# RMS-norm statistics: the two four-row partial sums are joined on the vector side before one set of ones-matmuls

A Trainium2 kernel in raw Bass, reviewed for correctness before it was run.

## The reference

~~~python
import math
import jax, jax.numpy as jnp
from jax import lax
import numpy as np
D_MODEL = 1024
BATCH = 1
SEQ = 1024
DEPTH = 1
DEC_BATCH = 8
DEC_SEQ = 8
PAST_LEN = 8192
PAGE_SIZE = 128
D_MIX = D_MODEL
RG_WIDTH = D_MIX // 2
RG_HEADS = 8
RG_HEAD_DIM = RG_WIDTH // RG_HEADS
CONV_WIDTH = 4
RG_C = 8.0
GLA_WIDTH = D_MIX - RG_WIDTH
GLA_HEADS = 4
GLA_DV = GLA_WIDTH // GLA_HEADS
GLA_DK = GLA_DV // 2
GLA_KEY_WIDTH = GLA_HEADS * GLA_DK
GLA_GATE_RANK = 16
GLA_GATE_NORMALIZER = 16.0
GLA_CHUNK = 32
D_FF = 2816
N_MEM = 256
XA_HEADS = 4
XA_HEAD_DIM = D_MODEL // XA_HEADS
EPS = 1e-6
OFF_RG_X = 0
OFF_RG_Y = OFF_RG_X + RG_WIDTH
OFF_Q = OFF_RG_Y + RG_WIDTH
OFF_K = OFF_Q + GLA_KEY_WIDTH
OFF_V = OFF_K + GLA_KEY_WIDTH
OFF_G = OFF_V + GLA_WIDTH
OFF_A = OFF_G + GLA_WIDTH
D_IN = OFF_A + GLA_GATE_RANK
kernel_name = "hymba_rglru_gla_macaron_memxattn_step"
def rmsnorm(x, g):
    xf = x.astype(jnp.float32)
    xf = xf * lax.rsqrt(jnp.mean(xf * xf, axis=-1, keepdims=True) + EPS)
    return xf.astype(x.dtype) * g
def swiglu_ffn(x, g, w_gate, w_up, w_down):
    h = rmsnorm(x, g)
    return (jax.nn.silu(h @ w_gate) * (h @ w_up)) @ w_down
def causal_dwconv(xb, buf, w, b):
    T = xb.shape[1]
    xp = jnp.concatenate([buf, xb], axis=1)
    y = b + xp[:, 0:T] * w[0]
    for j in range(1, CONV_WIDTH):
        y = y + xp[:, j:j + T] * w[j]
    return y, xp[:, -(CONV_WIDTH - 1):]
def rglru(xc, h0, w_a, b_a, w_x, b_x, lam):
    B, T, _ = xc.shape
    xh = xc.reshape(B, T, RG_HEADS, RG_HEAD_DIM)
    r = jax.nn.sigmoid(jnp.einsum('bthi,hij->bthj', xh, w_a) + b_a).reshape(B, T, RG_WIDTH)
    i = jax.nn.sigmoid(jnp.einsum('bthi,hij->bthj', xh, w_x) + b_x).reshape(B, T, RG_WIDTH)
    log_a = -RG_C * jax.nn.softplus(-lam.astype(jnp.float32)) * r.astype(jnp.float32)
    a = jnp.exp(log_a)
    mult = jnp.sqrt(-jnp.expm1(2.0 * log_a))
    u = mult * (i * xc).astype(jnp.float32)
    u = u.at[:, 0].add(a[:, 0] * h0.astype(jnp.float32))
    def combine(lhs, rhs):
        return (lhs[0] * rhs[0], rhs[0] * lhs[1] + rhs[1])
    _, hs = lax.associative_scan(combine, (a, u), axis=1)
    return hs, hs[:, -1]
def gla_chunked(q, k, v, log_a, S0):
    B, T, H, DK = q.shape
    DV = v.shape[-1]
    C = math.gcd(T, GLA_CHUNK)
    n = T // C
    def to_chunks(t):
        return t.reshape(B, n, C, H, t.shape[-1]).swapaxes(0, 1)
    mask = jnp.tril(jnp.ones((C, C), dtype=bool))
    def step(S, inp):
        qc, kc, vc, lac = inp
        b = jnp.cumsum(lac, axis=1)
        b_last = b[:, -1]
        qt = qc * jnp.exp(b)
        kt = kc * jnp.exp(-b)
        attn = jnp.where(mask, jnp.einsum('bihk,bjhk->bhij', qt, kt), 0.0)
        o = jnp.einsum('bihk,bhkv->bihv', qt, S) + jnp.einsum('bhij,bjhv->bihv', attn, vc)
        kd = kc * jnp.exp(b_last[:, None] - b)
        S = jnp.exp(b_last)[..., None] * S + jnp.einsum('bjhk,bjhv->bhkv', kd, vc)
        return S, o
    S, o = lax.scan(step, S0, (to_chunks(q), to_chunks(k), to_chunks(v), to_chunks(log_a)))
    return o.swapaxes(0, 1).reshape(B, T, H, DV), S
def memory_kv(mem, mem_norm, w_ck, w_cv):
    B = mem.shape[0]
    m = rmsnorm(mem, mem_norm)
    k = (m @ w_ck).reshape(B, N_MEM, XA_HEADS, XA_HEAD_DIM)
    v = (m @ w_cv).reshape(B, N_MEM, XA_HEADS, XA_HEAD_DIM)
    return k, v
def cross_attend(x, mem_k, mem_v, g, w_cq, w_co):
    B, T, _ = x.shape
    q = (rmsnorm(x, g) @ w_cq).reshape(B, T, XA_HEADS, XA_HEAD_DIM)
    s = jnp.einsum('bthd,bmhd->bhtm', q, mem_k).astype(jnp.float32) * (XA_HEAD_DIM ** -0.5)
    pr = jax.nn.softmax(s, axis=-1).astype(mem_v.dtype)
    o = jnp.einsum('bhtm,bmhd->bthd', pr, mem_v).reshape(B, T, D_MODEL)
    return o @ w_co
def token_mixer(h, conv_buf, rg_h0, gla_S0, p):
    B, T, _ = h.shape
    pin = h @ p['w_in']
    xb = pin[..., OFF_RG_X:OFF_RG_Y]
    yb = pin[..., OFF_RG_Y:OFF_Q]
    q = pin[..., OFF_Q:OFF_K].reshape(B, T, GLA_HEADS, GLA_DK)
    k = pin[..., OFF_K:OFF_V].reshape(B, T, GLA_HEADS, GLA_DK)
    v = pin[..., OFF_V:OFF_G].reshape(B, T, GLA_HEADS, GLA_DV)
    g = pin[..., OFF_G:OFF_A]
    a_low = pin[..., OFF_A:D_IN]
    xc, new_conv = causal_dwconv(xb, conv_buf, p['conv_w'], p['conv_b'])
    hs, rg_h = rglru(xc, rg_h0, p['rg_w_a'], p['rg_b_a'], p['rg_w_x'], p['rg_b_x'], p['rg_lambda'])
    rg_out = rmsnorm(hs.astype(h.dtype) * jax.nn.gelu(yb), p['rg_out_norm'])
    z = (a_low @ p['gla_w_a2'] + p['gla_b_a2']).astype(jnp.float32)
    log_a = (jax.nn.log_sigmoid(z) / GLA_GATE_NORMALIZER).reshape(B, T, GLA_HEADS, GLA_DK)
    o, S = gla_chunked(q.astype(jnp.float32) * (GLA_DK ** -0.5), k.astype(jnp.float32),
                       v.astype(jnp.float32), log_a, gla_S0.astype(jnp.float32))
    gla_out = rmsnorm(o.astype(h.dtype), p['gla_out_norm']).reshape(B, T, GLA_WIDTH) * jax.nn.silu(g)
    out = jnp.concatenate([rg_out, gla_out], axis=-1) @ p['w_out']
    return out, new_conv, rg_h.astype(h.dtype), S.astype(h.dtype)
def decoder_layer(x, mem_k, mem_v, conv_buf, rg_h0, gla_S0, p):
    x = x + 0.5 * swiglu_ffn(x, p['ffn1_norm'], p['ffn1_w_gate'], p['ffn1_w_up'], p['ffn1_w_down'])
    mix, new_conv, new_h, new_S = token_mixer(rmsnorm(x, p['mix_norm']), conv_buf, rg_h0, gla_S0, p)
    x = x + mix
    x = x + cross_attend(x, mem_k, mem_v, p['xattn_norm'], p['w_cq'], p['w_co'])
    x = x + 0.5 * swiglu_ffn(x, p['ffn2_norm'], p['ffn2_w_gate'], p['ffn2_w_up'], p['ffn2_w_down'])
    return x, new_conv, new_h, new_S
def setup_inputs(seed: int = 0) -> dict:
    key = jax.random.key(seed)
    ks = iter(jax.random.split(key, 48))
    f32 = jnp.float32
    def nrm(shape, scale):
        return jax.random.normal(next(ks), shape, f32) * scale
    def gain(n):
        return 1.0 + nrm((n,), 0.02)
    u = jax.random.uniform(next(ks), (RG_WIDTH,), f32, 0.9, 0.999)
    rg_lambda = jnp.log(u) - jnp.log1p(-u)
    return {
        "x_prompt": nrm((BATCH, SEQ, D_MODEL), 1.0),
        "x_sample": nrm((DEC_BATCH, DEC_SEQ, D_MODEL), 1.0),
        "cache_mem_k": nrm((DEC_BATCH, N_MEM, XA_HEADS, XA_HEAD_DIM), 1.0),
        "cache_mem_v": nrm((DEC_BATCH, N_MEM, XA_HEADS, XA_HEAD_DIM), 1.0),
        "state_conv": nrm((DEC_BATCH, CONV_WIDTH - 1, RG_WIDTH), 1.0),
        "state_rglru": nrm((DEC_BATCH, RG_WIDTH), 0.5),
        "state_gla": nrm((DEC_BATCH, GLA_HEADS, GLA_DK, GLA_DV), 0.5),
        "mem_prompt": nrm((BATCH, N_MEM, D_MODEL), 1.0),
        "ffn1_norm": gain(D_MODEL),
        "ffn1_w_gate": nrm((D_MODEL, D_FF), D_MODEL ** -0.5),
        "ffn1_w_up": nrm((D_MODEL, D_FF), D_MODEL ** -0.5),
        "ffn1_w_down": nrm((D_FF, D_MODEL), D_FF ** -0.5),
        "mix_norm": gain(D_MODEL),
        "w_in": nrm((D_MODEL, D_IN), D_MODEL ** -0.5),
        "conv_w": nrm((CONV_WIDTH, RG_WIDTH), CONV_WIDTH ** -0.5),
        "conv_b": nrm((RG_WIDTH,), 0.01),
        "rg_w_a": nrm((RG_HEADS, RG_HEAD_DIM, RG_HEAD_DIM), RG_HEAD_DIM ** -0.5),
        "rg_b_a": nrm((RG_HEADS, RG_HEAD_DIM), 0.01),
        "rg_w_x": nrm((RG_HEADS, RG_HEAD_DIM, RG_HEAD_DIM), RG_HEAD_DIM ** -0.5),
        "rg_b_x": nrm((RG_HEADS, RG_HEAD_DIM), 0.01),
        "rg_lambda": rg_lambda,
        "rg_out_norm": gain(RG_WIDTH),
        "gla_w_a2": nrm((GLA_GATE_RANK, GLA_KEY_WIDTH), GLA_GATE_RANK ** -0.5),
        "gla_b_a2": nrm((GLA_KEY_WIDTH,), 0.01),
        "gla_out_norm": gain(GLA_DV),
        "w_out": nrm((D_MIX, D_MODEL), D_MIX ** -0.5),
        "xattn_norm": gain(D_MODEL),
        "mem_norm": gain(D_MODEL),
        "w_cq": nrm((D_MODEL, D_MODEL), D_MODEL ** -0.5),
        "w_ck": nrm((D_MODEL, D_MODEL), D_MODEL ** -0.5),
        "w_cv": nrm((D_MODEL, D_MODEL), D_MODEL ** -0.5),
        "w_co": nrm((D_MODEL, D_MODEL), D_MODEL ** -0.5),
        "ffn2_norm": gain(D_MODEL),
        "ffn2_w_gate": nrm((D_MODEL, D_FF), D_MODEL ** -0.5),
        "ffn2_w_up": nrm((D_MODEL, D_FF), D_MODEL ** -0.5),
        "ffn2_w_down": nrm((D_FF, D_MODEL), D_FF ** -0.5),
        "final_norm": gain(D_MODEL),
    }
def reference(x_prompt, x_sample, cache_mem_k, cache_mem_v, state_conv, state_rglru, state_gla,
              mem_prompt, ffn1_norm, ffn1_w_gate, ffn1_w_up, ffn1_w_down, mix_norm, w_in,
              conv_w, conv_b, rg_w_a, rg_b_a, rg_w_x, rg_b_x, rg_lambda, rg_out_norm,
              gla_w_a2, gla_b_a2, gla_out_norm, w_out, xattn_norm, mem_norm, w_cq, w_ck, w_cv,
              w_co, ffn2_norm, ffn2_w_gate, ffn2_w_up, ffn2_w_down, final_norm):
    p = dict(ffn1_norm=ffn1_norm, ffn1_w_gate=ffn1_w_gate, ffn1_w_up=ffn1_w_up,
             ffn1_w_down=ffn1_w_down, mix_norm=mix_norm, w_in=w_in, conv_w=conv_w,
             conv_b=conv_b, rg_w_a=rg_w_a, rg_b_a=rg_b_a, rg_w_x=rg_w_x, rg_b_x=rg_b_x,
             rg_lambda=rg_lambda, rg_out_norm=rg_out_norm, gla_w_a2=gla_w_a2,
             gla_b_a2=gla_b_a2, gla_out_norm=gla_out_norm, w_out=w_out,
             xattn_norm=xattn_norm, w_cq=w_cq, w_co=w_co, ffn2_norm=ffn2_norm,
             ffn2_w_gate=ffn2_w_gate, ffn2_w_up=ffn2_w_up, ffn2_w_down=ffn2_w_down)
    dt = x_prompt.dtype
    Bp = x_prompt.shape[0]
    mem_k_p, mem_v_p = memory_kv(mem_prompt, mem_norm, w_ck, w_cv)
    xp = x_prompt
    conv_p = jnp.zeros((Bp, CONV_WIDTH - 1, RG_WIDTH), dt)
    h_p = jnp.zeros((Bp, RG_WIDTH), dt)
    S_p = jnp.zeros((Bp, GLA_HEADS, GLA_DK, GLA_DV), dt)
    for _ in range(DEPTH):
        xp, conv_p, h_p, S_p = decoder_layer(xp, mem_k_p, mem_v_p, conv_p, h_p, S_p, p)
    y_prompt = rmsnorm(xp, final_norm)
    xs = x_sample
    conv_s, h_s, S_s = state_conv, state_rglru, state_gla
    for _ in range(DEPTH):
        xs, conv_s, h_s, S_s = decoder_layer(xs, cache_mem_k, cache_mem_v, conv_s, h_s, S_s, p)
    y_sample = rmsnorm(xs, final_norm)
    return (y_prompt, y_sample, mem_k_p, mem_v_p, conv_p, h_p, S_p, conv_s, h_s, S_s)
_drawn_inputs = setup_inputs
def setup_inputs(seed=0):
    import zlib
    import numpy as np
    out = dict(_drawn_inputs(seed))
    spreads = {}
    factors = {'ffn1_norm': 4.962,
     'rg_b_a': 8.0,
     'rg_b_x': 8.0,
     'rg_out_norm': 5.089,
     'gla_b_a2': 8.0,
     'gla_out_norm': 8.0,
     'xattn_norm': 8.0,
     'mem_norm': 3.099,
     'ffn2_norm': 8.0,
     'final_norm': 2.683}
    for name, (base, spread) in spreads.items():
        noise = np.random.default_rng([zlib.crc32(name.encode()), seed]).standard_normal(out[name].shape)
        drawn = base * np.exp(spread * noise) if base else spread * noise
        out[name] = __import__('jax').numpy.asarray(drawn.astype(out[name].dtype))
    for name, factor in factors.items():
        out[name] = (out[name] * factor).astype(out[name].dtype)
    return out
~~~

## The kernel before

This version passed the check below.

Parts that the change does not touch are left out, as marked.

~~~python
from contextlib import ExitStack
import concourse.bass as bass
from concourse import mybir
P = 128
D = 1024
KT = D // P
FF = 2816
FT = FF // P
SEQ, NSEQ, TS = 1024, 8, 8
SAMPLE = NSEQ * TS
TOK = SEQ + SAMPLE
MEM = 256
HEADS = 4
RANK = 16
CH = 32
EPS = 1e-6
OFFS = [0, 384, 768]
NS = [384, 384, 320]
NMAX = 384
NPROMPT = [384, 384, 256]
TT = NMAX // P
F32 = mybir.dt.float32
F32R = mybir.dt.float32r
ALU = mybir.AluOpType
ACT = mybir.ActivationFunctionType
AX = mybir.AxisListType
GAINS = {"ffn1": 0, "mix": 8, "mem": 16, "xan": 24, "ffn2": 32, "fin": 40}
V_RGO, V_GLO = 48, 52
V_CW, V_CB = 53, 69
V_BA, V_BX, V_LAM, V_BA2 = 73, 77, 81, 85
V_EPS = 87
NV = 88
C_ONES, C_ID, C_ROW, C_M32, C_M8, C_SCAN, C_SCAN2 = 0, 128, 256, 264, 392, 456, 840
NC_A = 256
NCONST = 1160
ITS = FT // 2
FFN_TILES = 6 * ITS
STAGE_TILES = {"rg": (0, 8), "gla": (8, 12), "out": (20, 8), "memk": (28, 8), "memv": (36, 8), "cq": (44, 8), "co": (52, 8)}
STAGES = [("rg", 0), ("gla", 0), ("rg", 1), ("out", 0), ("gla", 1), ("rg", 2), ("out", 1), ("gla", 2),
          ("memk", 0), ("memv", 0), ("out", 2), ("cq", 0), ("co", 0), ("cq", 1), ("co", 1), ("cq", 2), ("co", 2)]
FIRST = {}
# ... lines 42 to 45 left out
MIX_TILES = _t
RING = 4
ROWS = sum(v[1] for v in STAGE_TILES.values())
STAGED = ROWS // (ITS - 1)
# ... lines 50 to 56 left out
GATES = [0, 4, 1, 5, 2, 6, 3, 7]
NORMS = {}
PAIRED = [("ffn1", 0), ("ffn1", 1), ("ffn1", 2), ("mix", 0), ("ffn2", 1), ("ffn2", 2)]
AFTER_XA = [("xan", 1), ("xan", 2), ("ffn2", 0)]
# ... lines 61 to 82 left out
TURN = {}
_used, _filled = [0] * 8, [0] * 8
_next = {0: 0, 4: 0}
def _turn(*key, full=True):
    ring = 0 if key[0] == "sc" or key[1] in ("ffn1", "ffn2") else 4
    if key[:3] in (("st", "ffn2", 0), ("rb", "ffn2", 0)):
# ... lines 89 to 100 left out
BESIDE_MIX = [("mix", 1), ("mix", 2), ("mem", 0)]
# ... lines 102 to 189 left out
def program(nc, a, out):
# ... lines 191 to 193 left out
    with ctx:
# ... lines 195 to 216 left out
        split = nc.dram_tensor("split", [ROWS, P, 2, 1024], F32, kind="Internal").ap()
        yb, q = at("yb", [P, KT, TOK], operands)
        sq_c, q = at("sq_c", [P, 4, NMAX], q)
        sq_d, _ = at("sq_d", [P, 4, NMAX], q)
        a_hi, a_lo = [None] * 3, [None] * 3
        for n in range(3):
            a_hi[n], o = at(f"a_hi{n}", [P, KT, NS[n]], o, F32R)
            a_lo[n], o = at(f"a_lo{n}", [P, KT, NS[n]], o, F32R)
        h_hi, h_lo = [None] * 2, [None] * 2
        frow, _ = at("frow", [P, 4, TOK], o)
        for i in range(2):
            h_hi[i], o = at(f"h_hi{i}", [P, TOK], o, F32R)
            h_lo[i], o = at(f"h_lo{i}", [P, TOK], o, F32R)
        sil, o = at("sil", [P, 2, NMAX], o)
        sq_b, _ = at("sq_b", [P, 4, NMAX], o - 4 * 2 * NMAX)
        hf, o = at("hf", [P, 2, NMAX], o)
        slot = 4096
        hole_hi = ffn_lo - 2 * slot
        hole_lo = ffn_lo + 4 * slot
        hole_raw = ffn_lo + 6 * slot + 4 * slot
        S, _ = at("S", [P, 8, 2, P], hole_hi)
        pt0, _ = at("pt0", [P, 2 * HEADS, P], hole_hi + slot)
        cmix, q = at("cmix", [P, NCONST - NC_A], hole_lo)
        pt1, _ = at("pt1", [P, 2 * HEADS, P], q)
        pt = [pt0, pt1]
        bd, q = at("bd", [P, 8, P], q)
        assert q <= hole_lo + 2 * slot, q - hole_lo - 2 * slot
        pr, _ = at("pr", [P, 2, HEADS, MEM], hole_raw)
        xn_hi_b, q = at("xn_hi_b", [P, KT, NMAX], ffn_end, F32R)
        xn_lo_b, q = at("xn_lo_b", [P, KT, NMAX], q, F32R)
        assert q <= operands
        pts, q = at("pts", [P, NSEQ, 2, P], ffn_end)
        prs, q = at("prs", [P, NSEQ, MEM], q)
        assert q <= operands
        xm_hi, q = at("xm_hi", [P, KT, MEM], ffn_end, F32R)
        xm_lo, q = at("xm_lo", [P, KT, MEM], q, F32R)
        memx, q = at("memx", [P, KT, MEM], q)
        assert q <= operands
        o = operands
        xn_hi, o = at("xn_hi", [P, KT, NMAX], o, F32R)
        xn_lo, o2 = at("xn_lo", [P, KT, NMAX], o, F32R)
        xh, xl = [xn_hi, xn_hi_b, xn_hi], [xn_lo, xn_lo_b, xn_lo]
        xq_h, xq_l = [xn_hi_b, xn_hi, xn_hi_b], [xn_lo_b, xn_lo, xn_lo_b]
        kc_b, q = at("kc_b", [P, 3, 2 * D], operands)
        assert q <= o2
        o = o2
        mo_hi, o2 = at("mo_hi", [P, KT, NMAX], o, F32R)
        B, _ = at("B", [P, 2, NMAX], o)
        I, _ = at("I", [P, 4, NMAX], o + 4 * 4 * NMAX)
        o = o2
        mo_lo, o2 = at("mo_lo", [P, KT, NMAX], o, F32R)
        Z, q = at("Z", [P, 2, NMAX], o)
        E_, _ = at("E_", [P, 2, NMAX], q)
        T_, _ = at("T_", [P, 4, NMAX], o + 4 * 4 * NMAX)
        osb, _ = at("osb", [P, 4, NMAX], o + 4 * 4 * NMAX)
        qa, _ = at("qa", [P, KT, NMAX], o)
        o = o2
        conv_rows = o
        xbuf, o = at("xbuf", [P, 4, 3 + NMAX], o)
        xs, o = at("xs", [P, 4, NSEQ, 3 + TS], o)
        ybuf, o = at("ybuf", [P, 4, NMAX], o)
        kmem, o2 = at("kmem", [P, KT, MEM], conv_rows)
        s0, _ = at("s0", [P, NSEQ, 2, P], o2)
        vmem, o2 = at("vmem", [P, 2, D], o2)
        o = max(o, o2)
        behind_memory = o
        al, _ = at("al", [P, NMAX], o)
        gg, o = at("gg", [P, 4, NMAX], o)
        vt, o = at("vt", [P, TT, 4 * P], o)
# ... lines 286 to 306 left out
        ps = ctx.enter_context(nc.psum_tensor("ps", [P, 8, 512], F32))
# ... lines 308 to 310 left out
        def sem(name):
            return ctx.enter_context(nc.semaphore(name))
# ... lines 313 to 341 left out
        def bank(*key):
            return ps[:, TURN[key][0], :]
        def fill_wait(eng, *key):
            b, used, _ = TURN[key]
            if used:
# ... lines 347 to 359 left out
        def norm_source(kind, n, q):
            N = NORMS[kind, n].N
# ... lines 362 to 366 left out
        GATE_UP_STEPS = 6 * ITS
        DOWNS = 3 * KT * ITS
        def wait_source(eng, kind, n):
# ... lines 370 to 375 left out
            elif kind == "glo":
                for t in range(TT):
                    for e in range(2):
                        read_wait(eng, "o", n, t, e)
            elif kind == "mem":
                eng.wait_ge(mem_in, 16)
            elif kind == "xan":
                eng.wait_ge(evicted, FIRST["out", n] + 8)
            elif kind == "ffn2":
                eng.wait_ge(evicted, FIRST["co", n] + 8)
            elif kind == "fin":
                eng.wait_ge(x_added, 2 * DOWNS - 3 * KT + KT * (n + 1))
        def sample_rows(dst, b):
            c = NPROMPT[2] + TS * b
            return dst[:, :, c:c + TS].rearrange("p (h c) t -> p h c t", c=2)
        def sample_cols(q, b):
            v = bank("ot", 2, q)[:, b % 2 * MEM:(b % 2 + 1) * MEM].rearrange("p (c h t) -> p h c t", c=2, h=HEADS)
            return v[:, :, :, TS * (b % 4):TS * (b % 4) + TS]
        def squares(kind, n, q):
            if (kind, n) == ("fin", 2):
                return (sq_c, sq_d)[q]
            return sq_b if q and (kind == "fin" or (kind, n) in (("ffn1", 0), ("ffn1", 1), ("mix", 0), ("ffn2", 1))) else sq
        def pair_rows(kind, n, i):
            if kind == "mix":
                return sq[:, 2 * i % 4:2 * i % 4 + 2, 0:NS[n]]
            return frow[:, 2 * i % 4:2 * i % 4 + 2, TOK - NS[n]:TOK]
        def pair_halves(kind, n, i):
            hi, lo = (xh[n], xl[n]) if kind == "mix" else (a_hi[n], a_lo[n])
            return hi[:, 2 * i:2 * i + 2, 0:NS[n]], lo[:, 2 * i:2 * i + 2, 0:NS[n]]
        def rows_apart(kind, n):
            return kind in ("ffn1", "fin") or kind == "ffn2" and n > 0
        @block.sync
        def _(sp):
            def load_x_half(h, done):
                sp.dma_start(x[:, 4 * h:4 * h + 4, tokens(0)], a["x"].rearrange("(k p) t -> p k t", p=P)[:, 4 * h:4 * h + 4, tokens(0)])\
                  .then_inc(done, 16)
            def load_x(n):
                sp.dma_start(x[:, :, tokens(n)], a["x"].rearrange("(k p) t -> p k t", p=P)[:, :, tokens(n)]).then_inc(x_in[n], 16)
# ... lines 414 to 428 left out
            def ffn_loads(f):
                G, X = f * GATE_UP_STEPS, f * DOWNS
                for k in range(6):
                    if f and k < RING:
                        sp.wait_ge(tile_done, MIX_TILES - RING + k + 1)
                    elif f and k == RING:
                        sp.wait_ge(evicted, MIX_TILES)
# ... lines 436 to 477 left out
            for t in range(MIX_TILES):
# ... lines 479 to 494 left out
                else:
                    sp.wait_ge(tile_done, t - RING + 1)
                sp.dma_start(w_sb[:, :, t % RING, :].bitcast(F32), split[row, :, :, :]).then_inc(raw_in[t % RING], 16)
                if t == FIRST["rg", 2] + 3:
                    sp.dma_start(memx[:, :, :], a["mem"].rearrange("(k p) t -> p k t", p=P)).then_inc(mem_in, 16)
                if t == FIRST["gla", 2] + 11:
                    sp.wait_ge(rg_out, 3)
# ... lines 502 to 524 left out
            for n in range(3):
                sp.wait_ge(normed, NORMS["fin", n].out0 + 1)
                store_y(n, slice(0, 4))
                if n == 2:
# ... lines 529 to 534 left out
        def _(pool):
            def low(slot_, count):
                pool.wait_ge(w_hi, count)
                nc.gpsimd.tensor_tensor(w_lo_sb[:, slot_, :], raw[:, slot_, :], w_hi_sb[:, slot_, :].bitcast(F32), ALU.subtract)\
                  .then_inc(w_lo, 1)
            def stage_low(it, j):
                pool.wait_ge(stage_hi, STAGED * it + j + 1)
                nc.gpsimd.tensor_tensor(st_w[:, j % 3, 1, :], st_raw[:, j % 3, 1, :], st_w[:, j % 3, 0, :].bitcast(F32), ALU.subtract)\
                  .then_inc(stage_lo, 1)
            def ffn(f):
# ... lines 545 to 553 left out
                    for k in range(4):
                        low(k, before + 6 * it + 7 + k)
                    if f == 0:
                        for j in range(3, 6):
                            stage_low(it, j)
                low(4, before + 6 * ITS - 1)
                low(5, before + 6 * ITS)
            halves = [0]
            def norm_sum(kind, n, q, done):
                p = NORMS[kind, n]
                buf = squares(kind, n, q)
                halves[0] += 1
                pool.wait_ge(squared, p.sq0 + q + 1)
                nc.gpsimd.tensor_tensor(buf[:, 0:2, 0:p.N], buf[:, 0:2, 0:p.N], buf[:, 2:4, 0:p.N], ALU.add).then_inc(pool_half, 1)
                pool.wait_ge(pool_half, halves[0])
                nc.gpsimd.tensor_tensor(buf[:, 0, 0:p.N], buf[:, 0, 0:p.N], buf[:, 1, 0:p.N], ALU.add).then_inc(done, 1)
            ffn(0)
            for n in range(2):
                norm_sum("mix", n + 1, 0, summed)
                norm_sum("mix", n + 1, 1, summed)
                norm_sum("rgo", n, 0, summed)
            pool.wait_ge(state_in, 16)
            nc.gpsimd.tensor_copy(xs[:, :, :, 0:3], taps_s[:, :, :, :]).then_inc(taps_in, 1)
            pool.wait_ge(taps_in, 1)
            pool.wait_ge(evicted, FIRST["rg", 2] + 4)
            nc.gpsimd.tensor_copy(taps_s[:, :, :, :], xs[:, :, :, TS:TS + 3]).then_inc(taps_out, 1)
            nc.gpsimd.tensor_copy(taps_p[:, :, :], xbuf[:, :, NPROMPT[2]:NPROMPT[2] + 3]).then_inc(taps_out, 1)
            norm_sum("mem", 0, 0, summed)
            norm_sum("mem", 0, 1, summed)
            norm_sum("rgo", 2, 0, summed)
            for n in range(3):
                norm_sum("xan", n, 0, summed)
                norm_sum("xan", n, 1, summed)
            norm_sum("ffn2", 0, 0, summed)
            norm_sum("ffn2", 0, 1, summed)
            ffn(1)
# ... lines 590 to 593 left out
        def _(act):
# ... lines 595 to 609 left out
            def norm_squares(kind, n, quads=(0, 1)):
                p = NORMS[kind, n]
                for q in quads[:p.quads]:
                    if (kind, n) == ("fin", 2):
                        act.wait_ge(x_added, 2 * DOWNS - KT + 4 * q + 4)
                    elif q == 0:
                        wait_source(act, kind, n)
                    if q == 0:
                        before = [k for k, v in NORMS.items() if v.index == p.index - 1]
                        if before and not rows_apart(*before[0]):
                            act.wait_ge(normed, p.out0)
                    if kind == "ffn1" and n == 0 and q:
                        act.wait_ge(x_half_in, 16)
                    if kind == "fin":
                        if n < 2:
                            act.wait_ge(sq_used, p.sq0 + q - 1)
                        act.wait_ge(hid_done, 2 * GATE_UP_STEPS)
                    elif kind == "mix" and n == 0 and q:
                        act.wait_ge(hid_done, GATE_UP_STEPS)
                    elif kind == "ffn1" and p.sq0 + q < 5:
                        if p.sq0 + q >= 2:
                            act.wait_ge(sq_used, p.sq0 + q - 1)
                    elif p.sq0 + q:
                        act.wait_ge(sq_used, p.sq0 + q)
                    nc.scalar.activation(squares(kind, n, q)[:, :, 0:p.N], norm_source(kind, n, q), ACT.Square).then_inc(squared, 1)
            def norm_root(kind, n):
                p = NORMS[kind, n]
                act.wait_ge(sq_used, p.sq0 + p.quads)
                m = p.groups * p.T
                if p.index >= 2:
                    act.wait_ge(scaled, p.index - 1)
                if kind == "glo":
                    ins = nc.scalar.activation(sq[:, 3, 0:p.N], bank("st", kind, n)[:, 0:p.N], ACT.Sqrt, bias=vec[:, V_EPS:V_EPS + 1],
                                               scale=1.0 / P)
                    release(ins, "st", kind, n)
                    return
                ins = nc.scalar.activation(st[:, p.index % 2, 0, 0:m], bank("st", kind, n)[:, 0:m], ACT.Sqrt, bias=vec[:, V_EPS:V_EPS + 1],
                                           scale=1.0 / (P * p.rows))
                release(ins, "st", kind, n)
            def norm(kind, n):
                norm_squares(kind, n)
# ... lines 651 to 658 left out
            def ffn(f):
                kinds = (("ffn1", "mix"), ("ffn2", "fin"))[f]
                def step(q0, s, first):
# ... lines 662 to 665 left out
                    N = NS[n]
# ... lines 667 to 737 left out
            def rg_gates(n):
                N = NS[n]
# ... lines 740 to 757 left out
            def rg_root(n):
                N = NS[n]
                act.wait_ge(mult_ready, n + 1)
                nc.scalar.activation(T_[:, :, 0:N], T_[:, :, 0:N], ACT.Sqrt).then_inc(root_mult, 1)
            def rg_gelu(n):
                N = NS[n]
                act.wait_ge(evicted, FIRST["rg", n] + 8)
                nc.scalar.activation(ybuf[:, :, 0:N], ybuf[:, :, 0:N], ACT.Gelu_apprx_tanh).then_inc(y_done, 1)
            def gla_act(n):
                N = NS[n]
# ... lines 768 to 772 left out
            def gla_exp(n):
                N = NS[n]
# ... lines 775 to 779 left out
            def gla_gate(n):
                N = NS[n]
# ... lines 782 to 899 left out
        def _(dve):
# ... lines 901 to 905 left out
            def norm_scale(kind, n):
                p = NORMS[kind, n]
                m = p.groups * p.T
                read_wait(dve, "st", kind, n)
                if p.index >= 2:
                    k2, n2 = list(NORMS)[p.index - 2]
                    full_wait(dve, "rb", k2, n2, NORMS[k2, n2].groups - 1)
                if kind == "glo":
                    nc.vector.reciprocal(sq[:, 3, 0:p.N], sq[:, 3, 0:p.N]).then_inc(scaled, 1)
                    return
                nc.vector.reciprocal(st[:, p.index % 2, 1, 0:m], st[:, p.index % 2, 0, 0:m]).then_inc(scaled, 1)
            def norm_sum(kind, n, q):
                p = NORMS[kind, n]
                dve.wait_ge(squared, p.sq0 + q + 1)
                buf = squares(kind, n, q)
                link(nc.vector.tensor_tensor(buf[:, 0:2, 0:p.N], buf[:, 0:2, 0:p.N], buf[:, 2:4, 0:p.N], ALU.add))
                nc.vector.tensor_tensor(buf[:, 0, 0:p.N], buf[:, 0, 0:p.N], buf[:, 1, 0:p.N], ALU.add).then_inc(summed, 1)
            def norm_head(kind, n, sums=(0, 1)):
                p = NORMS[kind, n]
                if p.rows > 1:
                    for q in sums[:p.quads]:
                        norm_sum(kind, n, q)
                norm_scale(kind, n)
            def norm_rows(kind, n, between=None):
                p = NORMS[kind, n]
                N = p.N
                rowbuf = frow[:, :, TOK - N:TOK] if rows_apart(kind, n) else sq[:, :, 0:N]
                gain = {"rgo": V_RGO, "glo": V_GLO}.get(kind) or GAINS[kind]
                for half in range(p.groups * p.rows // 4):
                    for r in range(4):
                        row = 4 * half + r
                        g = row // p.rows
# ... lines 938 to 1016 left out
            def norm_wait_free(kind, n):
                if kind == "mix" and n == 0:
                    dve.wait_ge(gu_done, GATE_UP_STEPS)
                if kind == "mix" and n == 2:
                    dve.wait_ge(tile_done, FIRST["gla", 0] + 12)
                if kind == "mem":
                    dve.wait_ge(tile_done, FIRST["gla", 1] + 12)
                if kind == "xan":
                    dve.wait_ge(tile_done, (FIRST["memv", 0] + 8, FIRST["gla", 2] + 12, FIRST["cq", 0] + 8)[n])
                if kind == "ffn2" and n == 0:
                    dve.wait_ge(tile_done, FIRST["cq", 2] + 8)
            def norm(kind, n):
                norm_head(kind, n)
                norm_wait_free(kind, n)
                norm_rows(kind, n)
            def ffn(f):
                G, X, Q = f * GATE_UP_STEPS, f * DOWNS, 3 * KT
                kinds = (("ffn1", "mix"), ("ffn2", "fin"))[f]
                def body(it, first, last=False):
                    q0 = 6 * it
                    for s in range(6):
                        ft, n = ffn_step(first, s)
                        N = NS[n]
# ... lines 1040 to 1063 left out
                    for n in range(3):
                        def add(m):
                            d = X + Q * it + KT * n + m
                            dve.wait_ge(down_done, d + 1)
                            if f or not first:
                                dve.wait_ge(x_added, d - Q + 1)
                            nc.vector.scalar_tensor_tensor(out=x[:, m, tokens(n)], in0=ps[:, m % 4, 0:NS[n]], scalar=0.5,
                                                           in1=x[:, m, tokens(n)], op0=ALU.mult, op1=ALU.add).then_inc(x_added, 1)
                        if last and n == 1:
                            add(0)
# ... lines 1074 to 1080 left out
                        elif last and n == 2 and f == 0:
                            norm_wait_free("mix", 0)
                            for i in range(4):
                                pair_scale("mix", 0, i)
# ... lines 1085 to 1099 left out
                body(ITS - 1, False, True)
            nc.vector.memset(st[:, 0, 0, 0:1], 1.0).then_inc(sqrt_ready, 1)
            ffn(0)
            def evict(kind, n, j):
                t = FIRST[kind, n] + j
                N = NS[n]
                dve.wait_ge(tile_done, t + 1)
                src = ps[:, t % RING, 0:N]
                if kind == "rg":
# ... lines 1109 to 1132 left out
            def evict_values(n):
                t = FIRST["gla", n]
                dve.wait_ge(tile_done, t + 4)
                for i in range(TT):
                    w = min(P, NS[n] - i * P)
# ... lines 1138 to 1162 left out
            def rg_vec(n, j):
                N, np_ = NS[n], NPROMPT[n]
                if j == 7:
# ... lines 1166 to 1168 left out
                    nc.vector.scalar_tensor_tensor(out=T_[:, :, 0:N], in0=xc[:, :, 0:N], scalar=1.0, in1=T_[:, :, 0:N],
                                                   op0=ALU.add, op1=ALU.mult).then_inc(mult_ready, 1)
                if j == 9:
                    dve.wait_ge(root_mult, n + 1)
# ... lines 1173 to 1191 left out
            def low_rank(n):
                N = NS[n]
# ... lines 1194 to 1196 left out
            def z_vec(n):
                N = NS[n]
# ... lines 1199 to 1256 left out
            dve.wait_ge(const_in, 32)
            nc.vector.tensor_reduce(sel[:, 0:1], ident[:, 0:P:32], AX.X, ALU.add).then_inc(sel_done, 1)
            dve.wait_ge(down_done, DOWNS)
            nc.vector.memset(w_al[:, :, :], 0.0)
# ... lines 1261 to 1263 left out
            dve.wait_ge(lam_done, 1)
            nc.vector.tensor_scalar(rgc[:, 2, :], rgc[:, 1, :], 1.0, None, ALU.add).then_inc(lam_done, 1)
            for j in range(4):
                evict("rg", 0, j)
# ... lines 1268 to 1279 left out
            link(nc.vector.tensor_scalar(rgc[:, 5, :], rgc[:, 3, :], 8.0, None, ALU.mult))
            nc.vector.tensor_scalar(rgc[:, 6, :], rgc[:, 3, :], -8.0, None, ALU.mult).then_inc(lam_done, 1)
            for j in range(4, 8):
                evict("rg", 0, j)
            for n in range(3):
# ... lines 1285 to 1325 left out
                else:
# ... lines 1327 to 1342 left out
                    for half in range(2):
                        t = FIRST["memv", 0] + 4 * half
                        dve.wait_ge(tile_done, t + 4)
                        for i in range(2):
                            ins = nc.vector.tensor_copy(vmem[:, i, 512 * half:512 * half + 512], ps[:, 2 * half + i, :])
# ... lines 1348 to 1350 left out
            def row_max(n, t):
# ... lines 1352 to 1357 left out
                link(ins)
                nc.vector.tensor_scalar(mx[0:w, i % 2, 1, :], mx[0:w, i % 2, 0, :], -1.0 / 16, None, ALU.mult).then_inc(max_done, 1)
            def normalise(n, t):
                w = P
# ... lines 1362 to 1438 left out
            norm_sum("fin", 2, 1)
            fin_rows(1, 0, 4)
            norm_scale("fin", 2)
            fin_rows(1, 4, 8)
            fin_rows(2, 0, 8)
        @block.tensor
        def _(pe):
            def split_mm(dst, w_h, w_l, x_h, x_l, start, stop):
                nc.tensor.matmul(dst, w_h, x_h, start=start, stop=False)
                nc.tensor.matmul(dst, w_h, x_l, start=False, stop=False)
                return nc.tensor.matmul(dst, w_l, x_h, start=False, stop=stop)
            def norm_stats(kind, n, quads=(0, 1)):
                p = NORMS[kind, n]
                dst = bank("st", kind, n)
                for q in quads[:p.quads]:
                    if q == 0:
                        fill_wait(pe, "st", kind, n)
                    if kind == "fin" and n and (n, q) != (2, 1):
                        pe.wait_ge(pool_summed, 2 * (n - 1) + q + 1)
                    elif kind == "fin" and n:
                        pe.wait_ge(summed, NORMS["fin", 1].sum0 + 1)
                    elif p.rows > 1:
                        pe.wait_ge(summed, p.sum0 + q + 1)
                    else:
                        pe.wait_ge(squared, p.sq0 + q + 1)
                    if kind == "glo":
                        for g in range(HEADS):
                            ins = nc.tensor.matmul(dst[32 * g:32 * g + 32, 0:p.N], ones[:, 0:32], sq[:, g, 0:p.N], start=True, stop=True)
                        ins.then_inc(sq_used, 1)
                        continue
                    for g in range(p.groups):
                        for t in range(p.T):
                            c = min(t * P, p.N - P)
                            ins = nc.tensor.matmul(dst[:, g * p.T + t:g * p.T + t + 1], squares(kind, n, q)[:, g, c:c + P], ones[:, 0:1],
                                                   start=(q == 0 and g == 0 and t == 0), stop=(q == p.quads - 1), skip_group_check=True)
                    ins.then_inc(sq_used, 1)
            def norm_spread(kind, n):
                p = NORMS[kind, n]
                pe.wait_ge(scaled, p.index + 1)
                if kind == "glo":
                    if n == 0:
                        pe.wait_ge(sel_done, 1)
                    for g in range(HEADS):
                        rows = slice(32 * g, 32 * g + 32)
                        fill_wait(pe, "rb", kind, n, g)
                        filled(nc.tensor.matmul(bank("rb", kind, n, g)[:, 0:p.N], sel[rows, 0:1].to_broadcast([32, P]),
                                                sq[rows, 3, 0:p.N], start=True, stop=True), "rb", kind, n, g)
                    return
                for g in range(p.groups):
                    fill_wait(pe, "rb", kind, n, g)
                    for t in range(p.T):
                        w = min(P, p.N - t * P)
                        col = g * p.T + t
                        ins = nc.tensor.matmul(bank("rb", kind, n, g)[:, t * P:t * P + w], st[:, p.index % 2, 1, col:col + 1].to_broadcast([P, P]),
                                               ident[:, P - w:P], start=True, stop=True)
                    filled(ins, "rb", kind, n, g)
# ... lines 1495 to 1497 left out
            def ffn(f):
                kinds = (("ffn1", "mix"), ("ffn2", "fin"))[f]
                T0 = f * FFN_TILES
                G, X, Q = f * GATE_UP_STEPS, f * DOWNS, 3 * KT
                def body(it, first, last=False):
                    for s in range(6):
# ... lines 1504 to 1507 left out
                        if first and ft == 0 and not paired:
                            pe.wait_ge(normed, NORMS[kinds[0], n].out0 + 2)
                        if n == 0:
                            pe.wait_ge(w_lo, T0 + 6 * it + 2 * ft + 2)
                        if f or not first or s >= 2:
                            pe.wait_ge(h_done, G + 6 * it + s - 1)
                        for u in range(2):
                            w = 2 * ft + u
                            for k in range(KT):
                                if paired and u == 0 and k % 2 == 0:
                                    pe.wait_ge(normed, NORMS[kinds[0], n].out0 + k // 2 + 1)
                                if first and s == 1 and u == 0 and k == 4:
                                    norm_spread(kinds[0], 1)
# ... lines 1521 to 1553 left out
            def weights_wait(k4, group):
                pe.wait_ge(raw_in[k4], 16 * (ITS + group + 1))
            def tile(t, k4, group, hi, lo, N, norm_of=None, half_of=None):
                weights_wait(k4, group)
                if isinstance(t, int) and t < 4:
# ... lines 1559 to 1561 left out
                for k in range(KT):
                    if norm_of in PAIRED and k % 2 == 0:
                        pe.wait_ge(normed, NORMS[norm_of].out0 + k // 2 + 1)
                    elif norm_of and norm_of not in PAIRED and k in (0, 4):
                        pe.wait_ge(normed, NORMS[norm_of].out0 + k // 4 + 1)
                    if half_of is not None and k == 4:
                        for i in range(TT):
                            read_wait(pe, "pv", half_of, i, 1)
                    c = slice(k * P, k * P + P)
                    ins = split_mm(ps[:, k4, 0:N], w_hi_sb[:, k4, c], w_lo_sb[:, k4, c], hi[:, k, 0:N], lo[:, k, 0:N],
                                   k == 0, k == KT - 1)
                ins.then_inc(tile_done, 1)
            def tiles(first, groups, hi, lo, N, norm_of=None):
                if first < 4 or groups == 1:
                    for t in range(first, first + RING * groups):
                        tile(t, t % RING, t // RING, hi, lo, N, norm_of if t == first else None)
                else:
                    with pe.Fori(0, groups) as g:
                        for k4 in range(RING):
                            tile(first + RING * g + k4, k4, first // RING + g, hi, lo, N)
            def token_tiles(first, hi, lo, N, between=lambda k4: None, banks=0, behind=0):
                pe.wait_ge(evicted, first - behind)
                for k4 in range(4):
                    weights_wait(k4, first // RING)
                    for kk in range(2):
                        k = 2 * k4 + kk
                        c = slice(kk * 512, kk * 512 + 512)
                        for i in range((N + P - 1) // P):
# ... lines 1590 to 1593 left out
                            ins = nc.tensor.matmul(dst, hi[:, k, r], w_lo_sb[:, k4, c], start=False, stop=(k == KT - 1))
                    ins.then_inc(tile_done, 1)
                    between(k4)
            def gates(n, js):
                N = NS[n]
# ... lines 1599 to 1601 left out
                for j in js:
                    fill_wait(pe, "gate", n, j)
                    fill_wait(pe, "gate", n, 4 + j)
                    for g in (j, 4 + j):
                        for h in range(2):
# ... lines 1607 to 1610 left out
            def low_rank(n):
                N = NS[n]
                fill_wait(pe, "low", n)
                for kk in range(2):
                    for part in (xh[n], xl[n]):
# ... lines 1616 to 1620 left out
            def decay_logits(n):
                N = NS[n]
                read_wait(pe, "low", n)
                for j in range(2):
                    fill_wait(pe, "z", n, j)
                    filled(nc.tensor.matmul(bank("z", n, j)[:, 0:N], w_a2[:, j * P:j * P + P], al[:, 0:N], start=True, stop=True), "z", n, j)
            def gla_scores(n, t):
                w = P if NPROMPT[n] > t * P else SAMPLE
                cols = slice(t * P, t * P + w)
                if t == 0:
                    pe.wait_ge(evicted, FIRST["gla", n] + 8)
                fill_wait(pe, "kdt", n, t)
                for p in range(2):
                    ins = nc.tensor.transpose(bank("kdt", n, t)[0:w, p * P:p * P + P], Z[:, p, cols], ident)
                filled(ins, "kdt", n, t)
                for e in range(2):
                    fill_wait(pe, "at", n, t, e)
                for p in range(2):
                    for e in range(2):
# ... lines 1640 to 1644 left out
            def gla_kv(n, t):
                read_wait(pe, "kdt", n, t)
                for c in range(P // CH):
                    fill_wait(pe, "kv", n, t, c)
                for p in range(2):
                    for c in range(P // CH):
# ... lines 1651 to 1657 left out
            def gla_out(n, t):
# ... lines 1659 to 1661 left out
                for e in range(2):
                    fill_wait(pe, "o", n, t, e)
                    read_wait(pe, "at", n, t, e)
                    for p in range(2):
# ... lines 1666 to 1684 left out
            def gla_sample_kv(lo, hi):
                read_wait(pe, "kdt", 2, 2)
                for b in range(lo, hi):
                    rows = slice(32 * (b // 4), 32 * (b // 4) + 32)
                    fill_wait(pe, "kvs", b)
                    for p in range(2):
                        for e in range(2):
# ... lines 1692 to 1697 left out
            tiles(FIRST["rg", 0], 2, xn_hi, xn_lo, NS[0], ("mix", 0))
            def one(kind, n, j, hi, lo, N, norm_of=None, half_of=None):
                t = FIRST[kind, n] + j
                tile(t, t % RING, t // RING, hi, lo, N, norm_of, half_of)
            def out_pair(n):
                N = NS[n]
                for half in range(2):
                    for j in range(2):
# ... lines 1706 to 1710 left out
                        elif j == 0:
                            pe.wait_ge(normed, NORMS["glo", n].out0 + 1)
                        for k in range(4 * half, 4 * half + 4):
                            c = slice(k * P, k * P + P)
                            ins = split_mm(ps[:, k4, 0:N], w_hi_sb[:, k4, c], w_lo_sb[:, k4, c], mo_hi[:, k, 0:N], mo_lo[:, k, 0:N],
                                           k == 0, k == KT - 1)
                        if half:
                            ins.then_inc(tile_done, 1)
            for n in range(3):
                beside = BESIDE_MIX[n]
# ... lines 1721 to 1795 left out
            def scores(n, t):
                if t == 0:
                    pe.wait_ge(evicted, FIRST["cq", n] + 8)
                for q in range(2):
                    fill_wait(pe, "sc", n, t, q)
                for q in range(2):
                    for hh in range(2):
# ... lines 1803 to 1807 left out
            def sample_scores(q):
                if q == 0:
                    pe.wait_ge(evicted, FIRST["cq", 2] + 8)
                fill_wait(pe, "sc", 2, 2, q)
                c = NPROMPT[2] + 32 * (q // 2)
                for b in (2 * q, 2 * q + 1):
# ... lines 1814 to 1823 left out
            def sample_probs_transpose(q):
                read_wait(pe, "sc", 2, 2, q)
                fill_wait(pe, "pt", 2, 2, q)
                for r in range(4):
                    ins = nc.tensor.transpose(bank("pt", 2, 2, q)[:, r * P:r * P + P], prs[:, 2 * q + r // 2, r % 2 * P:r % 2 * P + P], ident)
                filled(ins, "pt", 2, 2, q)
            def sample_attend(q):
                read_wait(pe, "pt", 2, 2, q)
                fill_wait(pe, "pv", 2, 2, q)
                for b in (2 * q, 2 * q + 1):
                    i = NSEQ + b
# ... lines 1835 to 1845 left out
            def sample_transpose(q):
                read_wait(pe, "pv", 2, 2, q)
                fill_wait(pe, "ot", 2, q)
                for r in range(4):
                    ins = nc.tensor.transpose(bank("ot", 2, q)[:, r * P:r * P + P], prs[:, 2 * q + r // 2, r % 2 * P:r % 2 * P + P], ident)
                filled(ins, "ot", 2, q)
            def probs_transpose(n, t):
                i = TT * n + t
                pe.wait_ge(pr_done, i + 1)
                for q in range(2):
                    fill_wait(pe, "pt", n, t, q)
                    for r in range(4):
                        h, mc = 2 * q + r // 2, r % 2
                        ins = nc.tensor.transpose(bank("pt", n, t, q)[:, r * P:r * P + P], pr[:, i % 2, h, mc * P:mc * P + P], ident)
                    filled(ins, "pt", n, t, q)
            def attend(n, t):
# ... lines 1862 to 1864 left out
                for q in range(2):
                    fill_wait(pe, "pv", n, t, q)
                    for r in range(4):
                        h, dc = 2 * q + r // 2, r % 2
# ... lines 1869 to 1941 left out
_OUTS = {"y": (D, TOK), "mem_k": (P, KT, MEM), "mem_v": (P, 2, D), "conv_p": (P, 4, 3), "h": (P, 4, 1 + NSEQ), "s_p": (P, 2, P),
         "conv_s": (P, 4, NSEQ, 3), "s_s": (P, NSEQ, 2, P)}
def kernel(**inputs):
# ... lines 1945 to 2001 left out
    for name, v in given.items():
        arrays[f"in_{name}"] = np.ascontiguousarray(v)
        a[name] = nc.dram_tensor(f"in_{name}", v.shape, mybir.dt.from_np(v.dtype), kind="ExternalInput").ap()
    for name, shape in _OUTS.items():
        out[name] = nc.dram_tensor(f"out_{name}", shape, F32, kind="ExternalOutput").ap()
# ... lines 2007 to 2018 left out
~~~

## The change

Each eight-row norm used to send two partial sums of squares through TensorE, accumulating both into its `st` bank. The change keeps the first half's sum in `first_sum`, adds it to the second half's sum on VectorE or GpSimd, and runs a single set of statistics matmuls. Where both halves share one squares buffer, the first sum goes to a new row: `acc_end` behind the FFN buffers, or `acc_mix` in the gap between `B` and `I`. Waits on `sq_used` and `summed` are rewritten to match, and the last matmul raises `sq_used` by `p.quads`.

~~~diff
--- before.py
+++ after.py
@@ -229,8 +229,9 @@
             h_lo[i], o = at(f"h_lo{i}", [P, TOK], o, F32R)
         sil, o = at("sil", [P, 2, NMAX], o)
         sq_b, _ = at("sq_b", [P, 4, NMAX], o - 4 * 2 * NMAX)
         hf, o = at("hf", [P, 2, NMAX], o)
+        acc_end, _ = at("acc_end", [P, NMAX], o)
         slot = 4096
         hole_hi = ffn_lo - 2 * slot
         hole_lo = ffn_lo + 4 * slot
         hole_raw = ffn_lo + 6 * slot + 4 * slot
@@ -260,9 +261,10 @@
         kc_b, q = at("kc_b", [P, 3, 2 * D], operands)
         assert q <= o2
         o = o2
         mo_hi, o2 = at("mo_hi", [P, KT, NMAX], o, F32R)
-        B, _ = at("B", [P, 2, NMAX], o)
+        B, acc_mix = at("B", [P, 2, NMAX], o)
+        acc_mix, _ = at("acc_mix", [P, NMAX], acc_mix)
         I, _ = at("I", [P, 4, NMAX], o + 4 * 4 * NMAX)
         o = o2
         mo_lo, o2 = at("mo_lo", [P, KT, NMAX], o, F32R)
         Z, q = at("Z", [P, 2, NMAX], o)
@@ -394,8 +396,14 @@
         def squares(kind, n, q):
             if (kind, n) == ("fin", 2):
                 return (sq_c, sq_d)[q]
             return sq_b if q and (kind == "fin" or (kind, n) in (("ffn1", 0), ("ffn1", 1), ("mix", 0), ("ffn2", 1))) else sq
+        def first_sum(kind, n):
+            if squares(kind, n, 0) is not squares(kind, n, 1):
+                return squares(kind, n, 0)[:, 0, 0:NORMS[kind, n].N]
+            return (acc_mix if kind in ("mix", "mem") else acc_end)[:, 0:NORMS[kind, n].N]
+        def one_buffer(kind, n):
+            return NORMS[kind, n].quads == 2 and squares(kind, n, 0) is squares(kind, n, 1)
         def pair_rows(kind, n, i):
             if kind == "mix":
                 return sq[:, 2 * i % 4:2 * i % 4 + 2, 0:NS[n]]
             return frow[:, 2 * i % 4:2 * i % 4 + 2, TOK - NS[n]:TOK]
@@ -565,9 +573,21 @@
                 halves[0] += 1
                 pool.wait_ge(squared, p.sq0 + q + 1)
                 nc.gpsimd.tensor_tensor(buf[:, 0:2, 0:p.N], buf[:, 0:2, 0:p.N], buf[:, 2:4, 0:p.N], ALU.add).then_inc(pool_half, 1)
                 pool.wait_ge(pool_half, halves[0])
-                nc.gpsimd.tensor_tensor(buf[:, 0, 0:p.N], buf[:, 0, 0:p.N], buf[:, 1, 0:p.N], ALU.add).then_inc(done, 1)
+                if p.quads == 2 and q == 0:
+                    if kind in ("mix", "mem"):
+                        pool.wait_ge(tile_done, FIRST["out", n - 1 if kind == "mix" else 1] + 8) if (kind, n) != ("mix", 1) else None
+                    pool.wait_ge(sq_used, p.sq0)
+                    nc.gpsimd.tensor_tensor(first_sum(kind, n), buf[:, 0, 0:p.N], buf[:, 1, 0:p.N], ALU.add).then_inc(done, 1)
+                    return
+                ins = nc.gpsimd.tensor_tensor(buf[:, 0, 0:p.N], buf[:, 0, 0:p.N], buf[:, 1, 0:p.N], ALU.add)
+                if p.quads == 2:
+                    halves[0] += 1
+                    ins.then_inc(pool_half, 1)
+                    pool.wait_ge(pool_half, halves[0])
+                    ins = nc.gpsimd.tensor_tensor(buf[:, 0, 0:p.N], buf[:, 0, 0:p.N], first_sum(kind, n), ALU.add)
+                ins.then_inc(done, 1)
             ffn(0)
             for n in range(2):
                 norm_sum("mix", n + 1, 0, summed)
                 norm_sum("mix", n + 1, 1, summed)
@@ -621,17 +641,16 @@
                     if kind == "ffn1" and n == 0 and q:
                         act.wait_ge(x_half_in, 16)
                     if kind == "fin":
                         if n < 2:
-                            act.wait_ge(sq_used, p.sq0 + q - 1)
+                            act.wait_ge(sq_used, p.sq0)
                         act.wait_ge(hid_done, 2 * GATE_UP_STEPS)
                     elif kind == "mix" and n == 0 and q:
                         act.wait_ge(hid_done, GATE_UP_STEPS)
-                    elif kind == "ffn1" and p.sq0 + q < 5:
-                        if p.sq0 + q >= 2:
-                            act.wait_ge(sq_used, p.sq0 + q - 1)
-                    elif p.sq0 + q:
-                        act.wait_ge(sq_used, p.sq0 + q)
+                    elif q and one_buffer(kind, n):
+                        act.wait_ge(summed, p.sum0 + 1)
+                    elif p.sq0:
+                        act.wait_ge(sq_used, p.sq0)
                     nc.scalar.activation(squares(kind, n, q)[:, :, 0:p.N], norm_source(kind, n, q), ACT.Square).then_inc(squared, 1)
             def norm_root(kind, n):
                 p = NORMS[kind, n]
                 act.wait_ge(sq_used, p.sq0 + p.quads)
@@ -918,9 +937,16 @@
                 p = NORMS[kind, n]
                 dve.wait_ge(squared, p.sq0 + q + 1)
                 buf = squares(kind, n, q)
                 link(nc.vector.tensor_tensor(buf[:, 0:2, 0:p.N], buf[:, 0:2, 0:p.N], buf[:, 2:4, 0:p.N], ALU.add))
-                nc.vector.tensor_tensor(buf[:, 0, 0:p.N], buf[:, 0, 0:p.N], buf[:, 1, 0:p.N], ALU.add).then_inc(summed, 1)
+                if q == 0:
+                    dve.wait_ge(sq_used, p.sq0)
+                    nc.vector.tensor_tensor(first_sum(kind, n), buf[:, 0, 0:p.N], buf[:, 1, 0:p.N], ALU.add).then_inc(summed, 1)
+                    return
+                link(nc.vector.tensor_tensor(buf[:, 0, 0:p.N], buf[:, 0, 0:p.N], buf[:, 1, 0:p.N], ALU.add))
+                if (kind, n) == ("fin", 2):
+                    dve.wait_ge(pool_summed, 3)
+                nc.vector.tensor_tensor(buf[:, 0, 0:p.N], buf[:, 0, 0:p.N], first_sum(kind, n), ALU.add).then_inc(summed, 1)
             def norm_head(kind, n, sums=(0, 1)):
                 p = NORMS[kind, n]
                 if p.rows > 1:
                     for q in sums[:p.quads]:
@@ -1450,12 +1476,13 @@
             def norm_stats(kind, n, quads=(0, 1)):
                 p = NORMS[kind, n]
                 dst = bank("st", kind, n)
                 for q in quads[:p.quads]:
-                    if q == 0:
-                        fill_wait(pe, "st", kind, n)
-                    if kind == "fin" and n and (n, q) != (2, 1):
-                        pe.wait_ge(pool_summed, 2 * (n - 1) + q + 1)
+                    if p.quads == 2 and q == 0:
+                        continue
+                    fill_wait(pe, "st", kind, n)
+                    if kind == "fin" and n == 1:
+                        pe.wait_ge(pool_summed, 2)
                     elif kind == "fin" and n:
                         pe.wait_ge(summed, NORMS["fin", 1].sum0 + 1)
                     elif p.rows > 1:
                         pe.wait_ge(summed, p.sum0 + q + 1)
@@ -1469,10 +1496,10 @@
                     for g in range(p.groups):
                         for t in range(p.T):
                             c = min(t * P, p.N - P)
                             ins = nc.tensor.matmul(dst[:, g * p.T + t:g * p.T + t + 1], squares(kind, n, q)[:, g, c:c + P], ones[:, 0:1],
-                                                   start=(q == 0 and g == 0 and t == 0), stop=(q == p.quads - 1), skip_group_check=True)
-                    ins.then_inc(sq_used, 1)
+                                                   start=(g == 0 and t == 0), stop=True, skip_group_check=True)
+                    ins.then_inc(sq_used, p.quads)
             def norm_spread(kind, n):
                 p = NORMS[kind, n]
                 pe.wait_ge(scaled, p.index + 1)
                 if kind == "glo":
~~~

## The check

The check is the build for the chip, then a run in the instruction-level simulator with its race detector on. The run must end, and the outputs must be finite and agree with the reference within bounds. The ways it can end:

A. it passes
B. a data race: two accesses to the same memory (SBUF, PSUM or DRAM) that nothing orders, a PSUM bank conflict among them
C. a semaphore race: a wait that different increments can meet, or an increment or clear that is not ordered with a wait and can change what the wait sees
D. deadlock or hang: instructions wait on each other for ever, whether the build finds the cycle, the simulator stops, or the run times out
E. NaN or inf turns up in an output or on the way
F. wrong values: finite, but they differ from the reference by more than the check allows
G. a read of memory that was never written or still holds another tile's data, or an access out of bounds
H. the build refuses the kernel: no space, an operand or instruction that the hardware rules do not allow, or a check of the builder such as low-precision accumulation
I. the chip stops the program with an error

## The review, before the run

**Least trusted place: the new GpSimd wait before writing `acc_mix`.** `B` fills the first 3072 bytes of `mo_hi`, `acc_mix` the next 1536, and `I` starts at byte 6144. So `acc_mix` avoids both but is exactly `mo_hi[:, 2, :]`. The out projection reads that row, so a write for a later norm must follow the previous group's `out` tiles. The guard is

`pool.wait_ge(tile_done, FIRST["out", n - 1 if kind == "mix" else 1] + 8)`, skipped for `("mix", 1)`.

Here `n` is the norm's own group. `BESIDE_MIX` pairs trip 0 with mix 1, trip 1 with mix 2 and trip 2 with mem 0. The last `out` before mem is out 1, as written. The last `out` before mix 2 is out 0, yet the expression selects out 1.

Counting tiles from `STAGES` with 8 for rg, 12 for gla and 8 for out:
- rg0 0–7, gla0 8–19, rg1 20–27, out0 28–35
- gla1 36–47, rg2 48–55, out1 56–63

GpSimd therefore waits for `tile_done >= 64` before the first sum of mix 2.

Reaching 64 needs two things that sit behind that wait:
- rg 2 (tiles 48–55) multiplies `xh[2]`, the normalised mix 2 rows. Those need its statistics, and `norm_stats` waits `summed >= p.sum0 + 2` from this same GpSimd code. ACT's second squares also wait `summed >= p.sum0 + 1`.
- out 1 reads `mo_hi` rows made by rgo 1. Its sum, `norm_sum("rgo", n, 0, summed)` with n = 1, follows both mix 2 sums in GpSimd program order.

No other engine raises `summed` for mix 2. The ring loads do not help either, because SP waits `tile_done >= t - RING + 1`. GpSimd waits on TensorE, and TensorE waits on GpSimd through ACT and VectorE. Waiting for out 0 (count 36) would have been enough.

**Other checks**

- ffn1 0 and 1: the halves use `sq` and `sq_b`, and `first_sum` is `sq[:, 0]`. ACT now waits `sq_used >= p.sq0` (2 for ffn1 1) before reusing either buffer. The preceding statistics supply that count.
- ffn1 2: one buffer. ACT's second squares wait `summed >= p.sum0 + 1`, after the first sum has read `sq`. Safe.
- VectorE reads `first_sum` after its own earlier write. Two linked instructions lie between, so completion in order covers it.
- GpSimd puts `pool_half` waits between dependent adds, and `halves` is incremented for the extra add. The Trainium skill's GPSIMD Engine Reference says consecutive Pool instructions are not ordered across cores; the waits between these dependent adds are present.
- `sq_used`: one increment of 2 per eight-row norm and 1 for rgo and glo. Totals match `sq0`, and no remaining wait needs an odd intermediate value inside an eight-row norm.
- PSUM `st` bank: for an eight-row norm only the first matmul has `start`, and the others write distinct columns. By the skill's PSUM page, the first matmul clears the bank's bits and later columns overwrite, so dropping accumulation is sound. `fill_wait` still runs once per norm, since q = 0 is skipped for two-half norms.
- fin 1 waits `pool_summed >= 2`. For fin 2, VectorE waits `pool_summed >= 3` before adding `sq_c`, and TensorE then waits on VectorE's `summed`. Consistent.
- mix 1 needs no out wait. Its squares follow mix 0's statistics, and no out projection has yet read `mo_hi`.
- Numerics: only the addition order in fp32 changes.
- `acc_end` directly follows `hf`, and the mixer buffers that might overlap it are not shown. A conflict in the xan norms cannot be excluded, but it would come after the stall above.

A: 4%, B: 6%, C: 2%, D: 83%, E: 0.5%, F: 1.5%, G: 1%, H: 1.5%, I: 0.5%

Forecast: D

## The result

The version deadlocked.

~~~text
DeadlockException: Deadlock detected!
simulate(): machine quiescent with 32 timeline(s) still parked — deadlock:
  core 0 I-12360: parked on DeviceAcquire { device: Engine { engine: Activation, component: WAIT_STAGE }, role: OTHER, parts: DeviceParts { mask: 65535, mode: 0 } }
  core 0 I-12361: parked on DeviceAcquire { device: Engine { engine: Activation, component: WAIT_STAGE }, role: OTHER, parts: DeviceParts { mask: 65535, mode: 0 } }
  core 0 I-12362: parked on DeviceAcquire { device: Engine { engine: Activation, component: WAIT_STAGE }, role: OTHER, parts: DeviceParts { mask: 65535, mode: 0 } }
  core 0 I-1334: parked on SemWait { wait: SyncWait { sync_type: semaphore, id: 143, ant_name: Some("summed"), wait_mode: sem_ge_imm, wait_value: Some(12), wait_reg: None }, receive_overhead_ns: 8 }
  core 0 I-1336: parked on DeviceAcquire { device: Engine { engine: Activation, component: WAIT_STAGE }, role: OTHER, parts: DeviceParts { mask: 65535, mode: 0 } }
  core 0 I-1338: parked on DeviceAcquire { device: Engine { engine: Activation, component: WAIT_STAGE }, role: OTHER, parts: DeviceParts { mask: 65535, mode: 0 } }
  core 0 I-1340: parked on DeviceAcquire { device: Engine { engine: Activation, component: WAIT_STAGE }, role: OTHER, parts: DeviceParts { mask: 65535, mode: 0 } }
  core 0 I-1341: parked on DeviceAcquire { device: Engine { engine: Activation, component: WAIT_STAGE }, role: OTHER, parts: DeviceParts { mask: 65535, mode: 0 } }
  core 0 I-1343: parked on DeviceAcquire { device: Engine { engine: Activation, component: WAIT_STAGE }, role: OTHER, parts: DeviceParts { mask: 65535, mode: 0 } }
  core 0 I-2766: parked on SemWait { wait: SyncWait { sync_type: semaphore, id: 181, ant_name: Some("root_mult"), wait_mode: sem_ge_imm, wait_value: Some(2), wait_reg: None }, receive_overhead_ns: 7 }
  core 0 I-2768: parked on DeviceAcquire { device: Engine { engine: DVE, component: WAIT_STAGE }, role: OTHER, parts: DeviceParts { mask: 65535, mode: 0 } }
  core 0 I-2769: parked on DeviceAcquire { device: Engine { engine: DVE, component: WAIT_STAGE }, role: OTHER, parts: DeviceParts { mask: 65535, mode: 0 } }
  core 0 I-2770: parked on DeviceAcquire { device: Engine { engine: DVE, component: WAIT_STAGE }, role: OTHER, parts: DeviceParts { mask: 65535, mode: 0 } }
  core 0 I-2771: parked on DeviceAcquire { device: Engine { engine: DVE, component: WAIT_STAGE }, role: OTHER, parts: DeviceParts { mask: 65535, mode: 0 } }
  core 0 I-2773: parked on DeviceAcquire { device: Engine { engine: DVE, component: WAIT_STAGE }, role: OTHER, parts: DeviceParts { mask: 65535, mode: 0 } }
[cut]
~~~

## The repair

A later version passed the same check. Against the failing version:

~~~diff
--- before.py
+++ after.py
@@ -569,20 +569,20 @@
             halves = [0]
             def norm_sum(kind, n, q, done):
                 p = NORMS[kind, n]
                 buf = squares(kind, n, q)
                 halves[0] += 1
                 pool.wait_ge(squared, p.sq0 + q + 1)
                 nc.gpsimd.tensor_tensor(buf[:, 0:2, 0:p.N], buf[:, 0:2, 0:p.N], buf[:, 2:4, 0:p.N], ALU.add).then_inc(pool_half, 1)
                 pool.wait_ge(pool_half, halves[0])
                 if p.quads == 2 and q == 0:
-                    if kind in ("mix", "mem"):
-                        pool.wait_ge(tile_done, FIRST["out", n - 1 if kind == "mix" else 1] + 8) if (kind, n) != ("mix", 1) else None
+                    if (kind, n) in (("mix", 2), ("mem", 0)):
+                        pool.wait_ge(tile_done, FIRST["out", 0 if kind == "mix" else 1] + 8)
                     pool.wait_ge(sq_used, p.sq0)
                     nc.gpsimd.tensor_tensor(first_sum(kind, n), buf[:, 0, 0:p.N], buf[:, 1, 0:p.N], ALU.add).then_inc(done, 1)
                     return
                 ins = nc.gpsimd.tensor_tensor(buf[:, 0, 0:p.N], buf[:, 0, 0:p.N], buf[:, 1, 0:p.N], ALU.add)
                 if p.quads == 2:
                     halves[0] += 1
                     ins.then_inc(pool_half, 1)
                     pool.wait_ge(pool_half, halves[0])
                     ins = nc.gpsimd.tensor_tensor(buf[:, 0, 0:p.N], buf[:, 0, 0:p.N], first_sum(kind, n), ALU.add)
~~~

## Why

**The fault.** One line in GpSimd's `norm_sum` guards the new row `acc_mix`, which shares bytes with row 2 of `mo_hi`:

`pool.wait_ge(tile_done, FIRST["out", n - 1 if kind == "mix" else 1] + 8) if (kind, n) != ("mix", 1) else None`

The `n` of a mix norm is the group being normalised. For mix 2 the expression picks `FIRST["out", 1]`. The lines that compute `FIRST` are left out. Counting through `STAGES` with the sizes in `STAGE_TILES` gives out 0 at tiles 28–35, rg 2 at 48–55 and out 1 at 56–63. The wait therefore asks for `tile_done >= 64`. The last projection that must have read `mo_hi` by then is out 0, which is done at a count of 36.

**Code order.** On GpSimd, `norm_sum("mix", 1, …)` and rgo 0 come first. Then comes the first sum of mix 2 with the wait for 64, before its own increment of `summed`. The second sum of mix 2 and the rgo 1 sum stand behind it.

On ACT, the second squares of mix 2 wait `act.wait_ge(summed, p.sum0 + 1)`. The sums ahead are two each for three ffn1 norms, two for mix 0, two for mix 1 and one for rgo 0. That makes 11, so the first sum of mix 2 is the twelfth. The message shows an instruction with ACT's others queued behind it, parked on `summed` with `wait_value: Some(12)`.

On VectorE, `dve.wait_ge(root_mult, n + 1)` stands in `rg_vec`. The message shows `root_mult` at `wait_value: Some(2)`, which is n = 1. That count comes from ACT's `rg_root(1)`. ACT executes in order and has not raised it, so `rg_root(1)` lies at or behind ACT's parked instruction.

**The cycle.**
- GpSimd waits for out 1.
- Out 1 multiplies `mo_hi`, whose recurrent rows need the rgo 1 norm. The rgo 1 sum is behind GpSimd's wait, and its input needs VectorE to pass `root_mult`.
- VectorE waits for ACT.
- ACT waits for the sum GpSimd has not made.

A second path closes too. rg 2 precedes out 1 and uses the normalised mix 2 rows, whose statistics wait for the second mix 2 sum.

**The repair.** The guard becomes `if (kind, n) in (("mix", 2), ("mem", 0)):` with `FIRST["out", 0 if kind == "mix" else 1] + 8`. For mix 1 there is still no wait on `tile_done`, and for mem the value is still out 1. The only value that changes is mix 2's, from 64 to 36.

Out 0 depends on rgo 0, whose sum precedes mix 2's in GpSimd order, so the wait can be met. It remains a real guard. `out_pair` raises `tile_done` in its second half and `tile` after its last row, both after row 2 is read, so 36 means out 0 has read row 2 of `mo_hi`. It is a cure, not a silencing. Rewriting the conditional expression as an `if` has no effect of its own.

**Not settled.** The tool text is cut, so GpSimd's and TensorE's parked waits are not visible. GpSimd's stop at 64 is inferred from the code. The repair changes nothing else and passes, which supports that inference.

## On a chip

The program would hang on a chip as well, because the waits form a cycle that no engine can break. This rests on the code and on the Trainium skill's page on debugging hangs, which names unsatisfiable semaphore waits as a cause; no chip run is shown.

## The review in hindsight

The forecast was right, and the deciding step was to put numbers on the guard: `FIRST["out", n - 1 …] + 8` evaluated for mix 2 gives 64, while the group's own consumer, rg 2, occupies tiles 48–55. Setting that beside GpSimd's program order, with the rgo 1 sum behind the mix 2 sums, closed the cycle before any run.

The review also named ACT's wait `summed >= p.sum0 + 1`, which is the wait the message shows with value 12. It proposed out 0 with count 36, which is what the repair uses. It did not follow the leg from ACT through `root_mult` to VectorE that the message also shows, but the conclusion did not need it.

Its open doubt about `acc_end` did not materialise: the repaired version leaves that buffer where it was and passes.

## What to carry to other kernels

When a scratch row borrows space from a buffer of a pipelined loop, evaluate the new guard for every group and compare it with the tile counts in stage order. A norm for group n may run beside the work of group n - 1, so the last finished reader can belong to group n - 2. Then check that everything the waiter itself must supply for the awaited count, directly or through other engines' waits, stands before the wait in the waiter's own instruction order. A missing guard can race, and a guard that waits for a reader which itself depends on the waiter's later work deadlocks.
